# A change to a kernel

A Trainium2 kernel in raw Bass. Each change is traced through the code before it is run; then its result is given, and at the end why.

## The inputs

From the reference program:

~~~python
D_MODEL = 1024
BATCH = 1
SEQ = 1024
DEPTH = 2
CHUNK = 64
N_MIXERS = 2
N_A_LAYERS = (DEPTH + 1) // 2
N_B_LAYERS = DEPTH // 2
RMS_EPS = 1e-6
A_HEAD_DIM = 128
A_HEADS = D_MODEL // A_HEAD_DIM
A_SUB = 16
A_NSUB = CHUNK // A_SUB
B_HEAD_DIM = 64
B_Q_HEADS = D_MODEL // B_HEAD_DIM
B_KV_HEADS = 2
B_GROUP = B_Q_HEADS // B_KV_HEADS
B_KV_WIDTH = B_KV_HEADS * B_HEAD_DIM
WINDOW = 128
WINDOW_CHUNKS = WINDOW // CHUNK
B_IN_WIDTH = D_MODEL + 2 * B_KV_WIDTH + D_MODEL
kernel_name = "hybrid_hgrn2_swa_sink_alibi_sandwich"
_drawn_inputs = setup_inputs
def setup_inputs(seed: int = 0) -> dict:
    key = jax.random.key(seed)
    ks = jax.random.split(key, 12)
    s = D_MODEL ** -0.5
    return {
        "x": jax.random.normal(ks[0], (BATCH, SEQ, D_MODEL), jnp.float32),
        "norm_pre": 1.0 + 0.02 * jax.random.normal(ks[1], (DEPTH, D_MODEL), jnp.float32),
        "norm_post": 1.0 + 0.02 * jax.random.normal(ks[2], (DEPTH, D_MODEL), jnp.float32),
        "a_w_in": s * jax.random.normal(ks[3], (N_A_LAYERS, D_MODEL, 4 * D_MODEL), jnp.float32),
        "a_lb_logits": 0.5 * jax.random.normal(ks[4], (N_A_LAYERS, D_MODEL), jnp.float32),
        "a_norm": 1.0 + 0.02 * jax.random.normal(ks[5], (N_A_LAYERS, D_MODEL), jnp.float32),
        "a_w_out": s * jax.random.normal(ks[6], (N_A_LAYERS, D_MODEL, D_MODEL), jnp.float32),
        "b_w_in": s * jax.random.normal(ks[7], (N_B_LAYERS, D_MODEL, B_IN_WIDTH), jnp.float32),
        "b_sinks": 0.5 * jax.random.normal(ks[8], (N_B_LAYERS, B_Q_HEADS), jnp.float32),
        "b_w_out": s * jax.random.normal(ks[9], (N_B_LAYERS, D_MODEL, D_MODEL), jnp.float32),
    }
def setup_inputs(seed=0):
    import zlib
    import numpy as np
    out = dict(_drawn_inputs(seed))
    spreads = {}
    factors = {'a_norm': 2.851, 'b_sinks': 3.059}
    for name, (base, spread) in spreads.items():
        noise = np.random.default_rng([zlib.crc32(name.encode()), seed]).standard_normal(out[name].shape)
        drawn = base * np.exp(spread * noise) if base else spread * noise
        out[name] = __import__('jax').numpy.asarray(drawn.astype(out[name].dtype))
    for name, factor in factors.items():
        out[name] = (out[name] * factor).astype(out[name].dtype)
    return out
~~~

## The kernel

This version passes the check below. Parts that the changes do not touch are left out, as marked.

~~~python
from collections import namedtuple
import numpy as np
import concourse.bass as bass
from concourse import mybir
F32 = mybir.dt.float32
F32R = mybir.dt.float32r
I32 = mybir.dt.int32
ALU = mybir.AluOpType
ACT = mybir.ActivationFunctionType
AX_X = mybir.AxisListType.X
P = 128
D = 1024
T = 1024
KB = D // P
X_SLOTS = 4
TB = T // P
HALF = 512
# ... lines 18 to 22 left out
HEADS = D // P
A_BLOCKS = 4
A_COLUMN = (D, 0, 3 * D, 2 * D)
DH = 64
KV = 2
NJ = 4
B_KV_BLOCKS = 2
GATE_COLUMN = D + 2 * KV * DH
MASKED = -1.0e30
FIRST_A = 0
# ... lines 33 to 38 stand in the diff
          b_w_out, identity, score_masks, alibi, out, x1_store):
    ds = bass.ds
    at = [(nc.sbuf_base + 31) // 32 * 32]
# ... lines 42 to 67 left out
    split_hi = sb("split_hi", [P, 2, KB, P], F32R)
    split_lo = sb("split_lo", [P, 2, KB, P], F32R)
# ... lines 70 to 83 left out
    woA_hi, woA_lo = z("woA_hi", [P, KB, D], F32R), z("woA_lo", [P, KB, D], F32R)
# ... lines 85 to 117 left out
    hB_hi, hB_lo = z("hB_hi", [P, KB, T], F32R), z("hB_lo", [P, KB, T], F32R)
    z = zoned(zone2)
    woB_hi, woB_lo = z("woB_hi", [P, KB, D], F32R), z("woB_lo", [P, KB, D], F32R)
# ... lines 121 to 127 left out
    ps = nc.alloc_psum_tensor("ps", [P, 8, HALF], F32)
    proj_ps = [ps[:, 0:2, :], ps[:, 2:4, :]]
# ... lines 130 to 132 left out
    names = """
# ... lines 134 to 139 left out
        hi_ready lo_ready odd_lo_ready block_done last_half
        f_abs f_exp f_log f_neg_ready f_neg_exp f_neg_log log_f_ready log_nf_ready k_gate_ready
        log_f_full b_ready silu_q_ready gate_ready val_ready val_turned val_tok_ready
        k_dec_turned k_dec_tok_ready d3_ready e3q_ready e3k_ready q3_ready k3_ready d21_ready e21_ready
        k2_ready k1_ready dq1_ready eq1_ready q1_ready eb_ready dkd_ready ekd_ready decay_ready
# ... lines 145 to 151 stand in the diff
        exped sum_ready inverse_ready probs_ready probs_turned
        probs_t_ready pv_done o_ready
    """.split()
    S = namedtuple("Semaphores", names)(*(nc.alloc_semaphore(n) for n in names))
    raw_loaded = (S.raw_loaded0, S.raw_loaded1)
# ... lines 157 to 164 stand in the diff
    def raw_part(m):
        return w_raw[:, m % 2].rearrange("p a b -> p (a b)").rearrange("p (a b) -> p a b", a=2)
    def first(value):
        return isinstance(value, int) and value == 0
    def row_tile(dram, t):
        return dram[0, ds(t * P, P), :].rearrange("p (k n) -> p k n", k=KB)
    def mixed_tile(t):
        return mixed[:, :, ds(t * P, P)]
# ... lines 173 to 183 left out
    with nc.Block() as block:
        @block.sync
        def _(sp):
            a_cols = a_w_in[0].rearrange("(k p) n -> p k n", p=P)
            b_cols = b_w_in[0].rearrange("(k p) n -> p k n", p=P)
            def load(slot, source, n):
                if not (isinstance(n, int) and n < 2):
                    sp.wait_ge(raw_loaded[slot], 16)
                    sp.wait_ge(S.lo_ready, n - 1)
                sp.dma_start(w_raw[:, slot], source).then_inc(raw_loaded[slot], 16)
            def a_head(h, first_block=0):
                for j in range(first_block, A_BLOCKS):
                    column = h * P + A_COLUMN[j]
# ... lines 197 to 209 stand in the diff
            def load_x(t):
                sp.dma_start(x_in[:, t], x[0, t * P:(t + 1) * P, :]).then_inc(x_in_loaded[t], 16)
            load_x(0)
            sp.dma_start(gain_in[:], gain_row(norm_pre, 0)).then_inc(S.gain_in_loaded, 16)
# ... lines 214 to 216 left out
            load(1, a_cols[:, :, ds(A_COLUMN[1], P)], FIRST_A + 1)
            load_x(3)
# ... lines 219 to 232 stand in the diff
            pool.dma_start(masks[:], score_masks).then_inc(S.const_loaded, 16)
            with nc.allow_non_contiguous_dma("columns of 1024 numbers"):
# ... lines 235 to 238 left out
                for blk in range(2):
                    pool.dma_start(sink[blk * DH:(blk + 1) * DH],
                                   b_sinks[0].rearrange("(j b e) -> b j e", j=NJ, b=2)[blk]
                                   .partition_broadcast(DH)).then_inc(S.const_loaded, 16)
            for t in range(X_SLOTS, TB):
                pool.wait_ge(S.in_scaled, t - X_SLOTS + 1)
                pool.dma_start(x_in[:, t % X_SLOTS], x[0, t * P:(t + 1) * P, :]).then_inc(x_in_loaded[t], 16)
# ... lines 246 to 251 stand in the diff
            def load_resid(source, layer, t, slot):
                pool.wait_ge(S.mix_lo_ready, t + (TB * layer + 1))
                pool.dma_start(mixed_tile(t), row_tile(source, t)).then_inc(resid_loaded[slot], 16)
            def store(target, layer, t, stored):
                pool.wait_ge(S.x1_ready, t + (TB * layer + 1))
                pool.dma_start(row_tile(target, t), mixed_tile(t)).then_inc(stored, 16)
# ... lines 258 to 265 left out
            pool.wait_ge(S.out_tile_done, TB)
# ... lines 267 to 285 left out
            def bands(g):
# ... lines 287 to 296 left out
                cols = slice(g * DH, (g + 1) * DH)
                pool.tensor_copy(v_band[:, 1:NCH:2, :], v_tok[:, :, cols])
# ... lines 299 to 308 stand in the diff
            with pool.Fori(1, TB // 2) as i:
                for slot in range(2):
# ... lines 311 to 316 left out
        def _(pe):
# ... lines 318 to 321 left out
            def three_pass(dst, w_hi, w_lo, v_hi, v_lo, start, stop):
                pe.matmul(dst, w_hi, v_hi, start=start, stop=False)
                pe.matmul(dst, w_lo, v_hi, start=False, stop=False)
                return pe.matmul(dst, w_hi, v_lo, start=False, stop=stop)
            def project(slot, half, h_hi, h_lo, rows=range(KB)):
                toks = slice(half * HALF, (half + 1) * HALF)
                for k in rows:
                    last = three_pass(proj_ps[slot][:, half, :], split_hi[:, slot, k, :], split_lo[:, slot, k, :],
                                      h_hi[:, k, toks], h_lo[:, k, toks], k == 0, k == KB - 1)
                return last
# ... lines 332 to 337 left out
            for j in range(2):
                pe.wait_ge(S.lo_ready, j + 1)
# ... lines 340 to 344 left out
            for j in range(2):
                project(j, 1, hA_hi, hA_lo).then_inc(S.block_done, 1)
            pe.wait_ge(S.ones_set, 1)
            pe.wait_ge(S.zeros_set, 4)
            def turn_values(p):
                pe.wait_ge(S.val_ready, p + 1)
                turn(val, mix_flat[0]).then_inc(S.val_turned, 1)
            def turn_keys(p):
                pe.wait_ge(S.k_dec_ready, p + 1)
                turn(k_dec, mix_flat[1]).then_inc(S.k_dec_turned, 1)
            def level(k, q, dst, done):
# ... lines 356 to 358 left out
                last.then_inc(done, 1)
            def level3(p):
                pe.wait_ge(S.q3_ready, p + 1)
                pe.wait_ge(S.k3_ready, p + 1)
                pe.wait_ge(S.val_tok_ready, p + 1)
                level(k3, q3, mix_flat[0], S.level3_done)
            def updates(p):
                pe.wait_ge(S.val_tok_ready, p + 1)
                pe.wait_ge(S.k_dec_tok_ready, p + 1)
                for r in range(NPAIR - 1):
                    cols = slice(r * P, (r + 1) * P)
                    last = pe.matmul(mix_flat[1][:, cols], k_dec[:, cols], val[:, cols], start=True, stop=True)
                last.then_inc(S.update_done, 1)
            def level2(p):
                pe.wait_ge(S.k2_ready, p + 1)
                pe.wait_ge(S.level3_kept, p + 1)
                level(k2, q3, mix_flat[0], S.level2_done)
            def level1(p):
                pe.wait_ge(S.k1_ready, p + 1)
                pe.wait_ge(S.q1_ready, p + 1)
                pe.wait_ge(S.state_step, p * (NPAIR - 1) + (NPAIR - 1))
                level(k1, q1, mix_flat[1], S.level1_done)
            def level0(p):
                pe.wait_ge(S.k_dec_a_ready, p + 1)
                pe.wait_ge(S.q_dec_b_ready, p + 1)
                pe.wait_ge(S.level2_kept, p + 1)
                for r in range(NPAIR):
                    last = pe.matmul(mix_ps[0][0:CHUNK, 0, r * CHUNK:(r + 1) * CHUNK], k_dec_a[:, r, :],
                                     q_dec_b[:, r, :], start=True, stop=True)
                last.then_inc(S.level0_done, 1)
            def outputs(p):
                pe.wait_ge(S.level1_kept, p + 1)
                pe.wait_ge(S.level0_kept, p + 1)
                pe.wait_ge(S.q_dec_ready, p + 1)
                for r in range(NPAIR):
                    cols = slice(r * P, (r + 1) * P)
                    last = pe.matmul(mix_flat[1][:, cols], val[:, cols], scores[:, r, :], start=True, stop=r == 0)
                    if r:
                        last = pe.matmul(mix_flat[1][:, cols], state[:, r - 1, :], q_dec[:, cols],
                                         start=False, stop=True)
                last.then_inc(S.o_done, 1)
            def means(p):
                pe.wait_ge(S.o_squared, p + 1)
                for half in range(2):
                    last = pe.matmul(mix_ps[0][:, half, :], ones[:], rstd[:, half * HALF:(half + 1) * HALF],
                                     start=True, stop=True)
                last.then_inc(S.mean_done, 1)
            def head_projections(h, between, first_block=0):
                free = ((S.gate_ready, 0), (S.val_ready, 0), (S.log_nf_ready, 1), (S.silu_q_ready, 1))
                for j in range(first_block, A_BLOCKS):
                    pe.wait_ge(S.lo_ready, h * A_BLOCKS + (j + 1))
                    sem, plus = free[j]
                    if plus or not first(h):
                        pe.wait_ge(sem, h + plus)
                    if j == 2:
                        pe.wait_ge(S.f_abs, h + 1)
                    for half in range(2):
                        last = project(j % 2, half, hA_hi, hA_lo)
                        if half == 1:
                            last.then_inc(S.block_done, 1)
                        elif j == A_BLOCKS - 1:
                            last.then_inc(S.last_half, 1)
                        for step in between[2 * j + half]:
                            step(h - 1)
            steps = ((turn_values, turn_keys), (level3, updates), (level2, level1), (level0,), (outputs,),
                     (means,), (), ())
# ... lines 425 to 475 stand in the diff
                    pe.wait_ge(S.q_odd_ready, p * 2 + 2)
                    pe.wait_ge(S.k_band_ready, p + 1)
                else:
                    pe.wait_ge(S.biased, p * 4 + c)
                for n in range(4):
                    for e, q in enumerate((q_even, q_odd)):
                        col = (2 * n + e) * P
                        last = pe.matmul(mix_flat[0][:, col:col + P], q[:, 4 * c + n].rearrange("p b q -> p (b q)"),
                                         k_band[:, 4 * c + n, :],
                                         start=True, stop=True)
                last.then_inc(S.logits_done, 1)
            def turn_probs(p, c):
                pe.wait_ge(S.probs_ready, p * 4 + (c + 1))
                if c:
                    pe.wait_ge(S.o_ready, p * 4 + c)
                src = logits[:, c % 2].rearrange("p n e k -> p (n e k)")
                turn(src, mix_flat[1]).then_inc(S.probs_turned, 1)
            def values_of(p, c):
                pe.wait_ge(S.probs_t_ready, p * 4 + (c + 1))
                if c == 0:
                    pe.wait_ge(S.v_band_ready, p + 1)
                for n in range(4):
                    for e in range(2):
                        last = pe.matmul(mix_ps[1][e * DH:(e + 1) * DH, 0, n * P:(n + 1) * P],
# ... lines 500 to 505 stand in the diff
            L, Tr, V = logits_of, turn_probs, values_of
            attention = ((), attn((L, 0)), (), attn((L, 1)), (), attn((Tr, 0), (L, 2)), attn((V, 0)), (),
                         attn((Tr, 1), (L, 3)), attn((V, 1)), (), attn((Tr, 2)), attn((V, 2)), (), attn((Tr, 3)),
                         attn((V, 3)))
            def step_projections(i, between):
                for j in range(4):
                    pe.wait_ge(S.lo_ready, i * 4 + (FIRST_B + 3 + j))
                    if j < 2:
                        if first(i):
                            pe.wait_ge((S.k_raw_ready, S.v_raw_ready)[j], 1)
                        else:
                            pe.wait_ge(S.q_even_ready, i * 2 + (j - 1))
                            pe.wait_ge(S.q_odd_ready, i * 2 + (j - 1))
                    else:
                        pe.wait_ge(S.gate_ready, i * 2 + (HEADS + j - 1))
                    for quarter in range(4):
                        rows = range(quarter % 2 * (KB // 2), (quarter % 2 + 1) * (KB // 2))
                        last = project(j % 2, quarter // 2, hB_hi, hB_lo, rows)
                        if quarter == 3:
                            last.then_inc(S.block_done, 1)
                        elif quarter == 1 and j == 3:
                            last.then_inc(S.last_half, 1)
                        for step in between[4 * j + quarter]:
                            step(i - 1)
# ... lines 530 to 544 stand in the diff
                nc.scalar.preload_act_table_set("natural_log_exp_and_others")
            def inverse_rms(source, junk, col, squared, logged, ready, n, loaded):
                act.wait_ge(S.cols_set, 2)
                for sem, value in loaded:
                    act.wait_ge(sem, value)
# ... lines 550 to 556 left out
            def split_block(n, slot, free):
                act.wait_ge(raw_loaded[slot], (n - slot) * 8 + 16)
                if free is not None:
                    act.wait_ge(*free)
                nc.scalar.copy(split_hi[:, slot], w_raw[:, slot]).then_inc(S.hi_ready, 1)
            def split_out_weights(layer, m, w_hi):
                n = (FIRST_AO, FIRST_BO)[layer]
                act.wait_ge(raw_loaded[m % 2], (n + m - m % 2) * 8 + 16)
                if m == 0:
                    act.wait_ge(S.last_half, (HEADS, HEADS + NJ)[layer])
                elif m == KB // 2:
                    act.wait_ge(S.block_done, (BLK_B, BLK_END)[layer])
                nc.scalar.copy(out_part(w_hi, m), raw_part(m)).then_inc(S.hi_ready, 1)
# ... lines 570 to 593 left out
            def value_buffer(p):
                act.wait_ge(S.block_done, p * A_BLOCKS + A_BLOCKS)
                nc.scalar.copy(val[:], flat(proj_ps[1])).then_inc(S.val_ready, 1)
            def values_by_token(p):
                act.wait_ge(S.val_turned, p + 1)
                nc.scalar.copy(val[:], mix_flat[0]).then_inc(S.val_tok_ready, 1)
            def keys_by_token(p):
                act.wait_ge(S.k_dec_turned, p + 1)
                nc.scalar.copy(k_dec[:], mix_flat[1]).then_inc(S.k_dec_tok_ready, 1)
# ... lines 603 to 637 left out
            def decays_far(h):
# ... lines 639 to 646 left out
                nc.scalar.activation(tmp1[:, 0:HALF], tmp1[:, 0:HALF], ACT.Exp).then_inc(S.eq1_ready, 1)
                act.wait_ge(S.dkd_ready, h + 1)
                nc.scalar.activation(tmp3[:], tmp3[:], ACT.Exp).then_inc(S.ekd_ready, 1)
            def keep_level0(p):
                act.wait_ge(S.level1_kept, p + 1)
                act.wait_ge(S.level0_done, p + 1)
                nc.scalar.copy(scores[0:CHUNK, :, CHUNK:P],
                               mix_ps[0][0:CHUNK, 0, :].rearrange("p (r c) -> p r c", c=CHUNK))\
                    .then_inc(S.level0_kept, 1)
            def square_output(p):
                act.wait_ge(S.o_done, p + 1)
                nc.scalar.activation(rstd[:], mix_flat[1], ACT.Square).then_inc(S.o_squared, 1)
            def inverse_head_rms(p):
                act.wait_ge(S.mean_done, p + 1)
                nc.scalar.activation(rstd[:], mix_flat[0], ACT.Ln, bias=eps_col[:]).then_inc(S.mean_logged, 1)
                act.wait_ge(S.mean_logged, p + 1)
                nc.scalar.activation(rstd[:], rstd[:], ACT.Exp, scale=-0.5).then_inc(S.rstd_ready, 1)
# ... lines 664 to 689 left out
            head(0, False, True)
            with act.Fori(1, HEADS - 1) as h:
# ... lines 692 to 703 stand in the diff
                nc.scalar.copy(split_hi[:, slot], mixed_tile(t)).then_inc(S.mix_hi_ready, 1)
            def norm_y(layer, t, slot, buffer):
                loaded = [(S.out_tile_done, t + (TB * layer + 1))]
# ... lines 707 to 710 left out
            def high_h(t, slot):
                act.wait_ge(S.h_turned, t + 1)
                nc.scalar.copy(hB_hi[:, :, ds(t * P, P)], mix_flat[slot].rearrange("p (k n) -> p k n", k=KB))\
                    .then_inc(S.h_hi_ready, 1)
# ... lines 715 to 725 stand in the diff
            with act.Fori(1, TB // 2 - 1) as i:
                for slot in range(2):
                    t = i * 2 + slot
                    split_mixed(0, t + 1, 1 - slot, ((S.out_tile_done, t),))
# ... lines 730 to 732 left out
            for t in (TB - 2, TB - 1):
                slot = t % 2
                if t + 1 < TB:
                    split_mixed(0, t + 1, 1 - slot, ((S.out_tile_done, t),))
# ... lines 737 to 746 stand in the diff
            nc.scalar.copy(v_raw[:], flat(proj_ps[1])).then_inc(S.v_raw_ready, 1)
            def next_blk(i, j):
                split_block(i * 4 + (FIRST_B + 2 + j), j % 2, (S.block_done, i * 4 + (BLK_B + j + 1)))
            def gate(i, blk):
                act.wait_ge(S.block_done, i * 4 + (BLK_B + 3 + blk))
                act.wait_ge(S.resid_stored, 16 * TB) if first(i) and blk == 0 else None
                nc.scalar.activation(mixed[:, ds(i * 2 + blk, 1), :].rearrange("p a n -> p (a n)"),
                                     flat(proj_ps[blk]), ACT.Silu).then_inc(S.gate_ready, 1)
            def even_queries(i, blk):
                act.wait_ge(S.zeroB_set, 4)
                act.wait_ge(S.block_done, i * 4 + (BLK_B + 5 + blk))
                if blk == 0 and not first(i):
                    act.wait_ge(S.logits_done, i * 4)
                nc.scalar.activation(q_even[0:DH, :, blk, :], by_chunk(proj_ps[blk])[0:DH], ACT.Copy, scale=DH ** -0.5)\
                    .then_inc(S.q_even_ready, 1)
# ... lines 762 to 777 left out
            def step(i, previous, following):
# ... lines 779 to 796 left out
            def values_by_token_b():
                act.wait_ge(S.v_turned, 1)
                nc.scalar.copy(v_tok[:].rearrange("p t d -> p (t d)"), mix_flat[1]).then_inc(S.v_tok_ready, 1)
            values_by_token_b()
            step(0, False, True)
# ... lines 802 to 823 stand in the diff
            split_mixed(1, 2, 0, ((S.out_tile_done, TB + 1), (S.o_ready, 4 * NJ - 2)))
            probs_by_key(last, 3)
            norm_y(1, 1, 1, y_last)
            split_mixed(1, 3, 1, ((S.out_tile_done, TB + 2),))
            norm_y(1, 2, 0, y_last)
            act.wait_ge(S.o_ready, 4 * NJ)
# ... lines 830 to 836 left out
        def _(dve):
            v = nc.vector
            def split_block(n, slot):
                dve.wait_ge(S.hi_ready, n + 1)
                v.tensor_tensor(split_lo[:, slot], w_raw[:, slot], split_hi[:, slot].bitcast(F32), ALU.subtract)\
                    .then_inc(S.lo_ready, 1)
# ... lines 843 to 849 stand in the diff
            dve.wait_ge(S.keep_ones, 1)
            v.memset(chunks(scan_keep)[:, :, 0:1], 0.0).then_inc(S.keep_set, 1)
# ... lines 852 to 857 left out
            def low_in(t):
                dve.wait_ge(S.in_hi_ready, t + 1)
                cols = slice(t * P, (t + 1) * P)
                v.tensor_tensor(hA_lo[:, :, cols], mix_flat[t % 2].rearrange("p (k n) -> p k n", k=KB),
                                hA_hi[:, :, cols].bitcast(F32), ALU.subtract).then_inc(S.in_lo_ready, 1)
# ... lines 863 to 870 left out
            v.tensor_tensor(lb_tmp[:], lb_tmp[:], lb_tmp[:], ALU.subtract).then_inc(S.bound_shifted, 1)
# ... lines 872 to 876 left out
            v.tensor_tensor(lb_col[:], lb_tmp[:], lb_tmp[:], ALU.subtract).then_inc(S.bound_prob, 1)
# ... lines 878 to 881 left out
            def keep(n, bank, done, kept, p):
# ... lines 883 to 885 left out
                dve.wait_ge(done, p + 1)
# ... lines 887 to 899 left out
            def forget_gate(h):
                f = flat(proj_ps[0])
                dve.wait_ge(S.block_done, h * A_BLOCKS + 1)
# ... lines 903 to 928 left out
            def near_operands(h):
# ... lines 930 to 952 left out
                v.tensor_tensor(chunks(tmp3), b_chunks[:, :, CHUNK - 1:CHUNK].broadcast_to([P, NCH, CHUNK]), b_chunks,
                                ALU.subtract).then_inc(S.dkd_ready, 1)
# ... lines 955 to 981 left out
            def norm_and_gate(p):
# ... lines 983 to 985 left out
                dve.wait_ge(S.gate_ready, p + 1)
                row = mixed[:, ds(p, 1), :].rearrange("p a n -> p (a n)")
                v.scalar_tensor_tensor(row, rstd[:], gn_col[:, ds(p, 1)], row, ALU.mult, ALU.mult)\
                    .then_inc(S.mixed_ready, 1)
            def head(h, previous, following):
# ... lines 991 to 1006 left out
                if following:
                    split_block(n + 4, 0)
                far_operands(h)
            head(0, False, True)
            with dve.Fori(1, HEADS - 1) as h:
# ... lines 1012 to 1029 stand in the diff
                    .then_inc(S.mix_lo_ready, 1)
            def add_y(layer, t, slot, buffer, gain):
                n = t + (TB * layer + 1)
                dve.wait_ge(S.y_rms, n)
                v.scalar_tensor_tensor(buffer[:, slot], flat(proj_ps[slot]), rms[:, slot:slot + 1], gain[:],
                                       ALU.mult, ALU.mult).then_inc(S.y_scaled, 1)
                dve.wait_ge(S.y_scaled, n)
                dve.wait_ge(resid_loaded[slot], (t - slot) * 8 + (64 * layer + 16))
                v.tensor_tensor(mixed_tile(t), buffer[:, slot].rearrange("p (k n) -> p k n", k=KB), mixed_tile(t),
                                ALU.add).then_inc(S.x1_ready, 1)
            def low_h(t, slot):
                dve.wait_ge(S.h_hi_ready, t + 1)
                cols = ds(t * P, P)
                v.tensor_tensor(hB_lo[:, :, cols], mix_flat[slot].rearrange("p (k n) -> p k n", k=KB),
                                hB_hi[:, :, cols].bitcast(F32), ALU.subtract).then_inc(S.h_lo_ready, 1)
            def scale_h(t, slot):
                dve.wait_ge(S.x1_rms, t + 1)
# ... lines 1047 to 1058 stand in the diff
            with dve.Fori(1, TB // 2 - 1) as i:
                for slot in range(2):
                    t = i * 2 + slot
                    split_mixed(0, t + 1, 1 - slot)
# ... lines 1063 to 1065 left out
            for t in (TB - 2, TB - 1):
                slot = t % 2
                if t + 1 < TB:
                    split_mixed(0, t + 1, 1 - slot)
# ... lines 1070 to 1079 stand in the diff
            dve.wait_ge(S.sinks_negated, 1)
            def odd_queries(i, blk):
                dve.wait_ge(S.zeroB_set, 4)
                dve.wait_ge(S.block_done, i * 4 + (BLK_B + 5 + blk))
                if blk == 0 and not first(i):
                    dve.wait_ge(S.logits_done, i * 4)
                v.tensor_scalar(q_odd[DH:P, :, blk, :], by_chunk(proj_ps[blk])[DH:P], DH ** -0.5, None, ALU.mult)\
                    .then_inc(S.q_odd_ready, 1)
            def shift(p, c):
# ... lines 1089 to 1101 left out
                rows = neg_max[:, buf].rearrange("p (n e) -> p n e", e=2)
                neg_sinks = sink[:, ds(p, 1), :].broadcast_to([P, 4, 2])
                v.scalar_tensor_tensor(rows, rows, -1.0, neg_sinks, ALU.mult, ALU.min).then_inc(S.max_ready, 1)
# ... lines 1105 to 1117 left out
            def gate_output(p, c):
                dve.wait_ge(S.pv_done, p * 4 + (c + 1))
                dve.wait_ge(S.gate_ready, p * 2 + (HEADS + 2))
# ... lines 1121 to 1125 left out
                last.then_inc(S.o_ready, 1)
            M, N, G = shift, normalise, gate_output
            def step(i, previous, following):
# ... lines 1129 to 1138 left out
                if following:
                    split_block(n + 4, 0)
                odd_queries(i, 0)
                attend((G, 3))
            step(0, False, True)
# ... lines 1144 to 1166 stand in the diff
            gate_output(last, 2)
            dve.wait_ge(S.gain_last_loaded, 16)
            add_y(1, 0, 0, y_last, gain_last)
            split_mixed(1, 2, 0)
# ... lines 1171 to 1195 left out
        for half in range(2):
# ... lines 1197 to 1218 left out
~~~

## The check

Each version is built for the chip and then run in the instruction-level simulator with its race detector on. The run must end, and the outputs must be finite and agree with the reference within bounds. A version can fail by a data race, a semaphore race, a deadlock, NaN or inf, wrong values, a read of memory that it has not written, or a refusal by the build. The simulator fills memory that was never written with NaN and refuses most reads of bytes that still belong to an earlier tile.

## Change 1, to the kernel above

~~~diff
--- before.py
+++ after.py
@@ -33,6 +33,7 @@
 FIRST_AO = FIRST_A + A_BLOCKS * HEADS
 FIRST_B = FIRST_AO + KB
 FIRST_BO = FIRST_B + B_KV_BLOCKS + 4 * NJ
+EARLY = (HEADS - 1, 2 * (NJ - 1))
 BLK_B = A_BLOCKS * HEADS
 BLK_END = BLK_B + B_KV_BLOCKS + 4 * NJ
 def build(nc, x, norm_pre, norm_post, a_w_in, a_lb_logits, a_norm, a_w_out, b_w_in, b_sinks,
@@ -145,7 +146,7 @@
         pair_decay_ready q_dec_b_ready q_dec_ready k_dec_a_ready k_dec_ready
         level3_done level2_done level1_done level0_done level3_kept level2_kept level1_kept level0_kept
         update_done state_step o_done o_squared mean_done mean_logged rstd_ready o_scaled mixed_ready
-        mix_hi_ready mix_lo_ready out_tile_done y_squared y_logged y_rms y_scaled x1_ready
+        early_hi_ready early_lo_ready mix_hi_ready mix_lo_ready out_tile_done y_squared y_logged y_rms y_scaled x1_ready
         x1_squared x1_logged x1_rms h_scaled h_turned h_hi_ready h_lo_ready
         k_raw_ready v_raw_ready v_turned v_tok_ready zeroB_set q_even_ready q_odd_ready
         k_band_ready v_swap_ready v_band_ready sinks_negated logits_done biased edge_masked max_part max_ready sink_shifted
@@ -157,8 +158,9 @@
     x_in_loaded = (S.x_in_loaded0, S.x_in_loaded1, S.x_in_loaded2, S.x_in_loaded3, S.x_in_loaded4, S.x_in_loaded5,
                    S.x_in_loaded6, S.x_in_loaded7)
     resid_loaded = (S.resid_loaded0, S.resid_loaded1)
-    def low_b(m):
-        return (S.odd_lo_ready, m // 2 + 1) if m % 2 else (S.lo_ready, FIRST_BO + m // 2 + 1)
+    def low_part(layer, m):
+        first_weight = (FIRST_AO, FIRST_BO)[layer]
+        return (S.odd_lo_ready, 4 * layer + m // 2 + 1) if m % 2 else (S.lo_ready, first_weight + m + 2)
     def out_part(w, m):
         half, k = m // 4, m % 4 * 2
         return w[:, k:k + 2, half * HALF:(half + 1) * HALF]
@@ -197,13 +199,14 @@
                     if not first(h):
                         column = sp.snap(column)
                     load(j % 2, a_cols[:, :, ds(column, P)], h * A_BLOCKS + (FIRST_A + j))
-            def out_weights(w, n, split):
+            def out_weights(layer, w):
+                n = (FIRST_AO, FIRST_BO)[layer]
                 for m in range(KB):
                     half, k = m // 4, m % 4 * 2
                     if m < 2:
                         sp.wait_ge(S.lo_ready, n + m - 1)
                     else:
-                        sp.wait_ge(*split(m - 2))
+                        sp.wait_ge(*low_part(layer, m - 2))
                     sp.dma_start(raw_part(m),
                                  w[0, k * P:(k + 2) * P, half * HALF:(half + 1) * HALF]
                                  .rearrange("(a p) n -> p a n", p=P)).then_inc(raw_loaded[m % 2], 16)
@@ -219,14 +222,15 @@
             a_head(0, 2)
             with sp.Fori(1, HEADS) as h:
                 a_head(h)
-            out_weights(a_w_out, FIRST_AO, lambda m: (S.lo_ready, FIRST_AO + m + 1))
+            out_weights(0, a_w_out)
             load(0, b_cols[:, :, D:D + P], FIRST_B)
+            sp.wait_ge(*low_part(0, KB - 1))
             load(1, b_cols[:, :, D + P:D + 2 * P], FIRST_B + 1)
             with sp.Fori(1, NJ + 1) as i:
                 for j in range(4):
                     column = i * 2 * P + ((GATE_COLUMN if j < 2 else 0) + (j % 2) * P - 2 * P)
                     load(j % 2, b_cols[:, :, ds(column, P)], i * 4 + (FIRST_B - 2 + j))
-            out_weights(b_w_out, FIRST_BO, low_b)
+            out_weights(1, b_w_out)
         @block.gpsimd
         def _(pool):
             pool.dma_start(ident[:], identity).then_inc(S.ident_loaded, 16)
@@ -246,6 +250,12 @@
             pool.memset(ones[:], 1.0 / P).then_inc(S.ones_set, 1)
             for t in (k1, k2, q1, scores):
                 pool.memset(t[:], 0.0).then_inc(S.zeros_set, 1)
+            def low_weights(layer, w_hi, w_lo):
+                for m in range(1, KB, 2):
+                    pool.wait_ge(S.hi_ready, (FIRST_AO, FIRST_BO)[layer] + m + 1)
+                    pool.tensor_tensor(out_part(w_lo, m), raw_part(m), out_part(w_hi, m).bitcast(F32), ALU.subtract)\
+                        .then_inc(S.odd_lo_ready, 1)
+            low_weights(0, woA_hi, woA_lo)
             pool.wait_ge(S.mixed_ready, HEADS)
             pool.dma_start(gain_post[:], gain_row(norm_post, 0)).then_inc(S.gains_loaded, 16)
             pool.dma_start(gain_pre[:], gain_row(norm_pre, 1)).then_inc(S.gains_loaded, 16)
@@ -299,10 +309,7 @@
                 pool.tensor_copy(v_band[:, 0:NCH:2, :], v_swap[:, :, cols]).then_inc(S.v_band_ready, 2)
             for g in range(KV):
                 bands(g)
-            for m in range(1, KB, 2):
-                pool.wait_ge(S.hi_ready, FIRST_BO + m + 1)
-                pool.tensor_tensor(out_part(woB_lo, m), raw_part(m), out_part(woB_hi, m).bitcast(F32), ALU.subtract)\
-                    .then_inc(S.odd_lo_ready, 1)
+            low_weights(1, woB_hi, woB_lo)
             pool.wait_ge(S.resid_stored, 16 * TB)
             for slot in range(2):
                 load_resid(x1_store, 1, slot, slot)
@@ -425,51 +432,79 @@
             head_projections(0, ((),) * 8, 2)
             with pe.Fori(1, HEADS) as h:
                 head_projections(h, steps)
-            for group in steps:
-                for step in group:
-                    step(HEADS - 1)
-            def out_tile(layer, t, slot, weights, free, between=((), ())):
+            last_head = HEADS - 1
+            def early(t, half, *rows):
+                early_rows(0, t, half, range(*rows))
+            def out_rows(layer, slot, half, rows):
+                w_hi, w_lo = ((woA_hi, woA_lo), (woB_hi, woB_lo))[layer]
+                cols = slice(half * HALF, (half + 1) * HALF)
+                for k in rows:
+                    last = three_pass(proj_ps[slot][:, half, :], split_hi[:, slot, k, :], split_lo[:, slot, k, :],
+                                      w_hi[:, k, cols], w_lo[:, k, cols], k == 0, k == KB - 1)
+                return last
+            def early_rows(layer, t, half, rows):
+                if rows[0] == 0 and half == 0:
+                    pe.wait_ge(S.early_lo_ready, 2 * layer + t + 1)
+                    banks = (((S.gate_ready, HEADS),), ((S.val_ready, HEADS),),
+                             ((S.q_even_ready, 2 * NJ - 1), (S.q_odd_ready, 2 * NJ - 1)),
+                             ((S.q_even_ready, 2 * NJ), (S.q_odd_ready, 2 * NJ)))[2 * layer + t]
+                    for sem, value in banks:
+                        pe.wait_ge(sem, value)
+                for k in rows:
+                    if t == 0 and k % 2 == 0:
+                        pe.wait_ge(*low_part(layer, half * 4 + k // 2))
+                    out_rows(layer, t, half, range(k, k + 1))
+            def out_tile(layer, t, slot):
                 pe.wait_ge(S.mix_lo_ready, t + (TB * layer + 1))
-                for sem, value in free:
-                    pe.wait_ge(sem, value)
-                w_hi, w_lo = weights
+                pe.wait_ge(S.y_scaled, t + (TB * layer - 1))
                 for half in range(2):
-                    cols = slice(half * HALF, (half + 1) * HALF)
-                    for k in range(KB):
-                        if first(t) and k % 2 == 0:
-                            m = half * 4 + k // 2
-                            pe.wait_ge(*(low_b(m) if layer else (S.lo_ready, FIRST_AO + m + 1)))
-                        last = three_pass(proj_ps[slot][:, half, :], split_hi[:, slot, k, :], split_lo[:, slot, k, :],
-                                          w_hi[:, k, cols], w_lo[:, k, cols], k == 0, k == KB - 1)
-                    if half:
-                        last.then_inc(S.out_tile_done, 1)
-                    for step in between[half]:
-                        step(NJ - 1)
+                    last = out_rows(layer, slot, half, range(KB))
+                last.then_inc(S.out_tile_done, 1)
             def turn_h(t, slot):
                 pe.wait_ge(S.h_scaled, t + 1)
                 turn(y_norm[:, slot], mix_flat[slot]).then_inc(S.h_turned, 1)
-            woA, woB = (woA_hi, woA_lo), (woB_hi, woB_lo)
-            out_tile(0, 0, 0, woA, ((S.gate_ready, HEADS),))
-            out_tile(0, 1, 1, woA, ((S.val_ready, HEADS),))
+            turn_values(last_head)
+            turn_keys(last_head)
+            early(0, 0, 0, 3)
+            level3(last_head)
+            updates(last_head)
+            early(0, 0, 3, EARLY[0])
+            level2(last_head)
+            early(0, 1, 0, 3)
+            level1(last_head)
+            early(0, 1, 3, 6)
+            level0(last_head)
+            early(1, 0, 0, 3)
+            outputs(last_head)
+            early(0, 1, 6, EARLY[0])
+            early(1, 0, 3, 5)
+            means(last_head)
+            early(1, 0, 5, EARLY[0])
+            early(1, 1, 0, 4)
+            pe.wait_ge(S.mix_lo_ready, 1)
+            for half in range(2):
+                last = out_rows(0, 0, half, range(EARLY[0], KB))
+            last.then_inc(S.out_tile_done, 1)
+            pe.wait_ge(S.mix_lo_ready, 2)
+            out_rows(0, 1, 0, range(EARLY[0], KB))
+            out_rows(0, 1, 1, range(4, KB)).then_inc(S.out_tile_done, 1)
             turn_h(0, 0)
             with pe.Fori(1, TB // 2) as i:
-                out_tile(0, i * 2, 0, woA, ((S.y_scaled, i * 2 - 1),))
+                out_tile(0, i * 2, 0)
                 turn_h(i * 2 - 1, 1)
-                out_tile(0, i * 2 + 1, 1, woA, ((S.y_scaled, i * 2),))
+                out_tile(0, i * 2 + 1, 1)
                 turn_h(i * 2, 0)
             pe.wait_ge(S.lo_ready, FIRST_B + 1)
             pe.wait_ge(S.y_scaled, TB - 1)
             pe.wait_ge(S.h_lo_ready, TB // 2)
             project(0, 0, hB_hi, hB_lo)
+            pe.wait_ge(S.lo_ready, FIRST_B + 2)
+            pe.wait_ge(S.y_scaled, TB)
+            project(1, 0, hB_hi, hB_lo)
             turn_h(TB - 1, 1)
             pe.wait_ge(S.h_lo_ready, TB)
-            project(0, 1, hB_hi, hB_lo).then_inc(S.block_done, 1)
-            pe.wait_ge(S.lo_ready, FIRST_B + 2)
-            pe.wait_ge(S.y_scaled, TB)
-            for half in range(2):
-                last = project(1, half, hB_hi, hB_lo)
-            last.then_inc(S.block_done, 1)
-            pe.wait_ge(S.v_raw_ready, 1)
+            for slot in range(2):
+                project(slot, 1, hB_hi, hB_lo).then_inc(S.block_done, 1)
             def logits_of(p, c):
                 if c == 0:
                     pe.wait_ge(S.q_even_ready, p * 2 + 2)
@@ -500,6 +535,7 @@
                                          v_band[:, 4 * c + n, :], probs_t[:, n, e, :], start=True, stop=True)
                 last.then_inc(S.pv_done, 1)
             def turn_v(p):
+                pe.wait_ge(S.v_raw_ready, 1)
                 turn(v_raw, mix_flat[1]).then_inc(S.v_turned, 1)
             def attn(*steps):
                 return tuple((lambda p, f=f, c=c: f(p, c)) for f, c in steps)
@@ -530,15 +566,33 @@
             step_projections(0, ((turn_v,),) + ((),) * 15)
             with pe.Fori(1, NJ) as i:
                 step_projections(i, attention)
-            for step in attn((L, 0), (L, 1), (Tr, 0), (L, 2), (V, 0), (Tr, 1), (L, 3), (V, 1)):
-                step(NJ - 1)
-            out_tile(1, 0, 0, woB, ((S.q_even_ready, 2 * NJ - 1), (S.q_odd_ready, 2 * NJ - 1)),
-                     (attn((Tr, 2)), attn((V, 2))))
-            out_tile(1, 1, 1, woB, ((S.q_even_ready, 2 * NJ), (S.q_odd_ready, 2 * NJ)),
-                     (attn((Tr, 3)), attn((V, 3))))
+            p = NJ - 1
+            logits_of(p, 0)
+            logits_of(p, 1)
+            early_rows(1, 0, 0, range(EARLY[1]))
+            turn_probs(p, 0)
+            logits_of(p, 2)
+            early_rows(1, 0, 1, range(EARLY[1]))
+            values_of(p, 0)
+            turn_probs(p, 1)
+            logits_of(p, 3)
+            early_rows(1, 1, 0, range(EARLY[1]))
+            values_of(p, 1)
+            turn_probs(p, 2)
+            pe.wait_ge(S.mix_lo_ready, TB + 1)
+            for half in range(2):
+                pe.wait_ge(*low_part(1, half * 4 + 3))
+                last = out_rows(1, 0, half, range(EARLY[1], KB))
+            last.then_inc(S.out_tile_done, 1)
+            values_of(p, 2)
+            pe.wait_ge(S.mix_lo_ready, TB + 2)
+            out_rows(1, 1, 0, range(EARLY[1], KB))
+            turn_probs(p, 3)
+            out_rows(1, 1, 1, range(KB)).then_inc(S.out_tile_done, 1)
+            values_of(p, 3)
             with pe.Fori(1, TB // 2) as i:
-                out_tile(1, i * 2, 0, woB, ((S.y_scaled, i * 2 + (TB - 1)),))
-                out_tile(1, i * 2 + 1, 1, woB, ((S.y_scaled, i * 2 + TB),))
+                out_tile(1, i * 2, 0)
+                out_tile(1, i * 2 + 1, 1)
         @block.scalar
         def _(act):
             def exp_and_log():
@@ -692,12 +746,32 @@
                 head(h, True, True)
             head(HEADS - 1, True, False)
             last = HEADS - 1
+            def weights_a(*ms):
+                for m in ms:
+                    split_out_weights(0, m, woA_hi)
+            def split_early(layer, t, free):
+                for sem, value in free:
+                    act.wait_ge(sem, value)
+                rows = slice(0, EARLY[layer])
+                nc.scalar.copy(split_hi[:, t, rows], mixed_tile(t)[:, rows]).then_inc(S.early_hi_ready, 1)
+            def split_late(layer, t, done):
+                act.wait_ge(*done)
+                rows = slice(EARLY[layer], KB)
+                nc.scalar.copy(split_hi[:, t, rows], mixed_tile(t)[:, rows]).then_inc(S.mix_hi_ready, 1)
+            weights_a(0, 1)
+            split_early(0, 0, ((S.mixed_ready, HEADS - 1), (S.block_done, BLK_B - 1)))
+            weights_a(2)
             value_buffer(last)
-            for k, step in enumerate((values_by_token, keys_by_token, None, None, keep_level0, square_output,
-                                      inverse_head_rms, None)):
-                split_out_weights(0, k, woA_hi)
-                if step:
-                    step(last)
+            weights_a(3)
+            values_by_token(last)
+            keys_by_token(last)
+            weights_a(4)
+            split_early(0, 1, ((S.block_done, BLK_B),))
+            weights_a(5, 6)
+            keep_level0(last)
+            weights_a(7)
+            square_output(last)
+            inverse_head_rms(last)
             def split_mixed(layer, t, slot, free):
                 for sem, value in free:
                     act.wait_ge(sem, value)
@@ -715,11 +789,11 @@
             def norm_x1(t, slot):
                 inverse_rms(mixed_tile(t), y_norm[:, slot].rearrange("p (k n) -> p k n", k=KB), 2 + slot,
                             S.x1_squared, S.x1_logged, S.x1_rms, t + 1, [(S.x1_ready, t + 1)])
-            split_mixed(0, 0, 0, ((S.mixed_ready, HEADS),))
-            split_mixed(0, 1, 1, ())
+            split_late(0, 0, (S.mixed_ready, HEADS))
+            split_late(0, 1, (S.mixed_ready, HEADS))
             norm_y(0, 0, 0, y_norm)
+            split_mixed(0, 2, 0, ((S.out_tile_done, 1),))
             norm_x1(0, 0)
-            split_mixed(0, 2, 0, ((S.out_tile_done, 1),))
             norm_y(0, 1, 1, y_norm)
             high_h(0, 0)
             norm_x1(1, 1)
@@ -737,10 +811,11 @@
                 else:
                     split_block(FIRST_B, 0, (S.out_tile_done, TB - 1))
                 norm_y(0, t, slot, y_norm)
+                if t == TB - 1:
+                    split_block(FIRST_B + 1, 1, (S.out_tile_done, TB))
                 high_h(t - 1, 1 - slot)
                 norm_x1(t, slot)
             high_h(TB - 1, 1)
-            split_block(FIRST_B + 1, 1, (S.out_tile_done, TB))
             split_block(FIRST_B + 2, 0, (S.block_done, BLK_B + 1))
             nc.scalar.copy(k_raw[:], flat(proj_ps[0])).then_inc(S.k_raw_ready, 1)
             split_block(FIRST_B + 3, 1, (S.block_done, BLK_B + 2))
@@ -802,22 +877,25 @@
             with act.Fori(1, NJ - 1) as i:
                 step(i, True, True)
             step(NJ - 1, True, False)
-            even_queries(NJ - 1, 1)
             last = NJ - 1
-            def weights(*ms):
+            def weights_b(*ms):
                 for m in ms:
                     split_out_weights(1, m, woB_hi)
-            weights(0, 1)
+            weights_b(0, 1)
+            split_early(1, 0, ((S.o_ready, 4 * (NJ - 1)), (S.block_done, BLK_END - 1)))
+            weights_b(2)
+            even_queries(last, 1)
             exp_logits(last, 0)
-            weights(2, 3)
+            weights_b(3)
             exp_logits(last, 1)
             probs_by_key(last, 0)
+            weights_b(4, 5, 6)
+            split_early(1, 1, ((S.block_done, BLK_END),))
             exp_logits(last, 2)
-            weights(4, 5)
             probs_by_key(last, 1)
-            split_mixed(1, 0, 0, ((S.o_ready, 4 * NJ - 3),))
-            weights(6, 7)
-            split_mixed(1, 1, 1, ())
+            split_late(1, 0, (S.o_ready, 4 * NJ - 3))
+            split_late(1, 1, (S.o_ready, 4 * NJ - 3))
+            weights_b(7)
             exp_logits(last, 3)
             probs_by_key(last, 2)
             norm_y(1, 0, 0, y_last)
@@ -843,7 +921,7 @@
             def split_out_weights(layer, m, w_hi, w_lo):
                 dve.wait_ge(S.hi_ready, (FIRST_AO, FIRST_BO)[layer] + m + 1)
                 v.tensor_tensor(out_part(w_lo, m), raw_part(m), out_part(w_hi, m).bitcast(F32), ALU.subtract)\
-                    .then_inc(S.lo_ready, 1)
+                    .then_inc(S.lo_ready, 2)
             v.memset(eps_col[:], EPS).then_inc(S.cols_set, 1)
             v.memset(one_col[:], 1.0).then_inc(S.cols_set, 1)
             v.memset(scan_keep[:], 1.0).then_inc(S.keep_ones, 1)
@@ -1012,18 +1090,29 @@
                 head(h, True, True)
             head(HEADS - 1, True, False)
             last = HEADS - 1
-            for k in range(2):
-                split_out_weights(0, k, woA_hi, woA_lo)
+            def split_early(layer, t):
+                dve.wait_ge(S.early_hi_ready, 2 * layer + t + 1)
+                rows = slice(0, EARLY[layer])
+                v.tensor_tensor(split_lo[:, t, rows], mixed_tile(t)[:, rows], split_hi[:, t, rows].bitcast(F32),
+                                ALU.subtract).then_inc(S.early_lo_ready, 1)
+            def split_late(layer, t):
+                dve.wait_ge(S.mix_hi_ready, TB * layer + t + 1)
+                rows = slice(EARLY[layer], KB)
+                v.tensor_tensor(split_lo[:, t, rows], mixed_tile(t)[:, rows], split_hi[:, t, rows].bitcast(F32),
+                                ALU.subtract).then_inc(S.mix_lo_ready, 1)
+            def weights_a(m):
+                split_out_weights(0, m, woA_hi, woA_lo)
+            weights_a(0)
+            split_early(0, 0)
+            weights_a(2)
             keep(0, 0, S.level3_done, S.level3_kept, last)
             states(last)
             keep(1, 0, S.level2_done, S.level2_kept, last)
-            for k in range(2, 5):
-                split_out_weights(0, k, woA_hi, woA_lo)
+            weights_a(4)
+            weights_a(6)
             keep(2, 1, S.level1_done, S.level1_kept, last)
-            for k in range(5, 7):
-                split_out_weights(0, k, woA_hi, woA_lo)
+            split_early(0, 1)
             norm_and_gate(last)
-            split_out_weights(0, 7, woA_hi, woA_lo)
             def split_mixed(layer, t, slot):
                 dve.wait_ge(S.mix_hi_ready, t + (TB * layer + 1))
                 v.tensor_tensor(split_lo[:, slot], mixed_tile(t), split_hi[:, slot].bitcast(F32), ALU.subtract)\
@@ -1047,12 +1136,12 @@
                 v.scalar_tensor_tensor(y_norm[:, slot].rearrange("p (k n) -> p k n", k=KB), mixed_tile(t),
                                        rms[:, 2 + slot:3 + slot], gain_pre[:].rearrange("p (k n) -> p k n", k=KB),
                                        ALU.mult, ALU.mult).then_inc(S.h_scaled, 1)
-            split_mixed(0, 0, 0)
-            split_mixed(0, 1, 1)
+            split_late(0, 0)
+            split_late(0, 1)
             dve.wait_ge(S.gains_loaded, 32)
             add_y(0, 0, 0, y_norm, gain_post)
+            split_mixed(0, 2, 0)
             scale_h(0, 0)
-            split_mixed(0, 2, 0)
             add_y(0, 1, 1, y_norm, gain_post)
             low_h(0, 0)
             scale_h(1, 1)
@@ -1070,10 +1159,11 @@
                 else:
                     split_block(FIRST_B, 0)
                 add_y(0, t, slot, y_norm, gain_post)
+                if t == TB - 1:
+                    split_block(FIRST_B + 1, 1)
                 low_h(t - 1, 1 - slot)
                 scale_h(t, slot)
             low_h(TB - 1, 1)
-            split_block(FIRST_B + 1, 1)
             split_block(FIRST_B + 2, 0)
             split_block(FIRST_B + 3, 1)
             dve.wait_ge(S.bias_loaded, 16)
@@ -1144,23 +1234,25 @@
             with dve.Fori(1, NJ - 1) as i:
                 step(i, True, True)
             step(NJ - 1, True, False)
-            odd_queries(NJ - 1, 1)
             last = NJ - 1
-            def weights(m):
+            def weights_b(m):
                 split_out_weights(1, m, woB_hi, woB_lo)
-            weights(0)
+            weights_b(0)
+            odd_queries(last, 1)
+            split_early(1, 0)
+            weights_b(2)
             shift(last, 0)
-            weights(2)
             shift(last, 1)
             normalise(last, 0)
+            weights_b(4)
+            weights_b(6)
+            split_early(1, 1)
             shift(last, 2)
             normalise(last, 1)
             gate_output(last, 0)
-            weights(4)
+            split_late(1, 0)
+            split_late(1, 1)
             gate_output(last, 1)
-            split_mixed(1, 0, 0)
-            weights(6)
-            split_mixed(1, 1, 1)
             shift(last, 3)
             normalise(last, 2)
             normalise(last, 3)
~~~

### Trace

1. Hunks in order.
- `EARLY = (7, 6)`: row counts per layer.
- Two new semaphores, `early_hi_ready` and `early_lo_ready`.
- `low_part(layer, m)`: odd m is met by Pool's `odd_lo_ready`, even m by `lo_ready`.
- SP: `out_weights` uses it, and one extra wait precedes the slot 1 load.
- Pool: `low_weights` now runs for layer 0 too.
- PE: the tail of head 7 is interleaved with early rows of output tiles 0 and 1 (banks 0 to 3). The `FIRST_B` projections are reordered, and the `v_raw_ready` wait moves into `turn_v`. The tail of layer 1 is interleaved likewise.
- ACT and DVE: `split_early` and `split_late`; weight parts and `split_block(FIRST_B + 1, 1)` move; DVE adds 2 to `lo_ready` per even part.

2. Weight counters. FIRST_AO=32, FIRST_B=40, FIRST_BO=58. DVE handles m=0,2,4,6 and takes `lo_ready` to 34,36,38,40; `low_part(0,m)` asks 32+m+2, the same numbers. Pool takes `odd_lo_ready` to 1..4, then 5..8 in layer 1, matching `4 * layer + m // 2 + 1`. Later waits such as `FIRST_B + 1`=41 still hold because 4×2=8. Each of these two weight counters is raised by the compute instructions of one engine, so no wait on them has two candidate increments.

3. Is a raw slot overwritten early? SP part m waits for low part m-2, which follows the `hi_ready` of that part, so both readers are done. `load(0, ..., FIRST_B)` asks `lo_ready` 39, reached only at 40, after m=6. Slot 1 holds m=7, read by Pool; the added `sp.wait_ge(*low_part(0, KB - 1))` asks 4. Closed. `split_block(41,1)` asks 40*8+16=336, which is 21 loads: 16+4+1.

4. Layer 0 early operands. `split_early(0,0)` writes `split_hi[:,0,0:7]` after `block_done` 31 (head 7, j=2, slot 0) and reads mixed rows 0..6 after `mixed_ready` 7. The pending gate writes row 7 only. Slot 1 waits for `block_done` 32. DVE waits `early_hi_ready` 1, 2; PE waits `early_lo_ready` 1, 2. `split_late` fills row 7 after `mixed_ready` 8. The residual DMA into a mixed tile waits for `mix_lo_ready`, which comes after DVE waited on both ACT reads.

5. Accumulation of tiles 0 and 1. Tile 0 half 0: rows 0-2, 3-6, then 7. Half 1: 0-2, 3-5, 6, then 7. Tile 1 half 0: 0-2, 3-4, 5-6, then 7; half 1: 0-3, then 4-7. Every row appears once, with start only at k=0. The four groups lie in banks 0,1,2,3 and the interleaved steps write banks 4 to 7. The Trainium skill's PSUM page says that a first matmul clears written bits of its own bank only, so no open group loses its sum. Bank release is by `gate_ready` 8 and `val_ready` 8, the last readers of those slots.

6. Do rows read weights before they exist? Tile 0 waits m=0,1,2,3 at k=0,2,4,6 of half 0 and m=4..7 in half 1. k=3 and k=5 lie in parts already waited. Tile 1 half 0 needs m up to 3, and half 1 rows 0-3 need m=4,5: all waited earlier by PE.

7. Deadlock in the layer 0 tail. PE stops at m=3: ACT `weights_a(3)` comes before `values_by_token`, raw 3 needs Pool m=1, free. PE then does level2; DVE `weights_a(4)` needs `level2_done`, and PE asks m=4 only after level2. m=5 needs ACT hi 5, after `keys_by_token` and `split_early(0,1)`, both free. m=6 is done by DVE before `keep(2)`. `early(1,0,0,3)` needs DVE `split_early(0,1)`, after `level1_done`, already issued. m=7 is split by ACT after `keep_level0`, which needs level0, issued before. `means` needs `square_output` after `weights_a(7)`. No cycle.

8. Loop and transition. `out_tile` t=2 waits `y_scaled` 1, t=3 waits 2, t=7 waits 6; layer 1 t=2 waits 9: equal to the removed expressions. `split_mixed(0,2,0)` waits `out_tile_done` 1. At the end PE wants `lo_ready` 42 and `y_scaled` 8 before `turn_h(7,1)`. DVE gives 8 in `add_y(0,7)`, then splits 41 ahead of `scale_h(7)`. ACT splits it after `norm_y` 7, on `out_tile_done` 8. Neither needs `h_turned` 8.

9. Moved `v_raw_ready`. `turn_v` now waits itself before reading `v_raw`; j=1 also waits before writing slot 1. Its target, `mix_flat[1]`, was last read by `low_h(7)`, and PE waited `h_lo_ready` 8. Closed.

10. Layer 1 data. `split_early(1,0)` waits `o_ready` 12 and `block_done` BLK_END-1; gates for groups 0..2 are rows 0..5, and the last group owns rows 6,7. `split_late` waits `o_ready` 13, tokens 0 to 255, which covers tiles 0 and 1. Banks are freed by queries 7 and 8. Tile 0 rows 6,7 wait for m=3 and m=7; tile 1 comes later.

11. Deadlock in the layer 1 tail. DVE splits 0 and 2 before `shift(3,0)`; ACT splits 0,1,2 before `even_queries(last,1)`, and raw 2 needs only DVE part 0. PE: L0, L1, rows with m=0,1,2, Tr0, L2 (`biased` 14). ACT `probs_by_key(0)` needs Tr0, then gives hi 4,5,6; DVE parts 4 and 6 follow `normalise(last,0)`. PE then takes m=4,5,6, V0, Tr1 (`o_ready` 13), L3 (`biased` 15). V1 needs `probs_by_key(1)`, after `exp_logits(last,2)`. Tr2 needs `normalise(last,2)`, behind both `split_late`s, V1 and shift 3, all satisfied. `mix_lo_ready` 9 and m=7 are free. V2 needs exp 3; Tr3 needs `o_ready` 15, after V2. V3 needs `probs_by_key(3)`, behind `out_tile_done` 9. It completes.

12. Does removing an earlier wait expose the weight zones? `weights_a(0)` formerly followed `value_buffer` (`block_done` 32), and `weights_b(0)` followed `even_queries` (BLK_END). Now only `last_half` 8 or 12 guards parts 0..3. Those parts write columns 0..511 of each k row; PE still reads tokens 512..1023 of hA or hB. With D=T the rows have equal strides, so the halves are disjoint if the tensors start at the same offset. The zone offsets are in omitted lines; `elif m == KB // 2: block_done` is fitted to exactly that overlay.

13. Operand rules: Pool's subtraction has all operands in SBUF, in the form already used in layer 1. The `[:, rows]` slices in `split_early` have shape [128,7,128] or [128,6,128] on both sides.

14. No printed line shows a fault. The riskiest access is the copy into `woA_hi` while head 7's last half block still runs, guarded by `act.wait_ge(S.last_half, ...)`; the offsets behind it are unseen. The forecast is a pass.

Verdict before the run: it passes the check (chance of passing: 82 in 100).

### Result

The version passed the check.

## Why change 1 passed

A near version failed with a data race:

~~~text
RaceCondition: Single-core race (core 0)
READ(woB_hi_111) without proper synchronization with prior op WRITE(woB_hi_111) which is Activation instruction #514, but this READ is only synchronized with Activation instructions through #513.
Prior Instruction I-3248 : ACT TensorCopy wait:S[raw_loaded1]>=528 out=[dt.float32r@woB_hi_111_set+6656:[[8192, 128], [1024, 2], [1, 512]]] in=[dt.float32@w_raw_67_set+1024:[[2048, 128], [1, 1024]]]  update:S[hi_ready]++1
[cut]
~~~

From that version to this one:

~~~diff
--- before.py
+++ after.py
@@ -582,4 +582,5 @@
             pe.wait_ge(S.mix_lo_ready, TB + 1)
             for half in range(2):
+                pe.wait_ge(*low_part(1, half * 4 + 3))
                 last = out_rows(1, 0, half, range(EARLY[1], KB))
             last.then_inc(S.out_tile_done, 1)
~~~

The weakest place is the late part of output tile 0 in layer 1. `EARLY[1]` is 6, so `early_rows` waits for parts at k = 0, 2, 4 only: m = 0, 1, 2 and 4, 5, 6. Rows 6 and 7 of half 1 come from part 7. `pe.wait_ge(*low_part(1, half * 4 + 3))` asks `odd_lo_ready` 8 there. Pool gives that count only after `hi_ready` 66, ACT's copy of part 7.

Without the line, the near version failed. The blamed write at offset 6656 = 6*1024 + 512 is k = 6, half 1, and its wait of 528 = (58 + 6)*8 + 16, so it is `weights_b(7)`. PE was ordered only through #513, likely `split_late(1, 1)`, reached through `turn_probs(p, 2)` and DVE's `normalise(last, 2)`; ACT issues `weights_b(7)` after that. `mix_lo_ready` 9 says nothing about part 7.

The same line in half 0 asks for 6, already implied by the 7 that part 5 required. Layer 0 has `EARLY[0]` = 7, so `early_rows` itself reaches k = 6 and waits for parts 3 and 7.

Rule, from the message and code: a PE read must be ordered after the ACT write by a semaphore chain covering that write.

On a chip. No chip run of this version is shown, and a pass in the simulator leaves that open.

The trace in hindsight. The forecast was right. Step 10 decided it: "Tile 0 rows 6,7 wait for m=3 and m=7", the very line the near version lacks, though it did not say that nothing else orders part 7.

Step 12 is false: "Now only `last_half` 8 or 12 guards parts 0..3". That holds for parts 0 to 2 in layer 0 and for parts 0 and 1 in layer 1. Part 3 follows `value_buffer(last)`, `block_done` 32, in layer 0, and `even_queries(last, 1)`, `block_done` 50, in layer 1. Steps 12 and 14 rest on zone offsets left out; the pass settles that doubt for the simulator. Step 10's claim that `o_ready` 13 covers tokens 0 to 255 also rests on left-out lines of `gate_output`. Step 14 named another access as riskiest.

To carry over. When a loop over weight parts is cut into early and late rows and its waits sit only on the early ones, list the parts that the late rows read and find a wait that covers each; readiness of the other operand covers a part only where its semaphore chain covers the writes of that part.
